# A change to a kernel

A Trainium2 kernel in raw Bass. Each change is traced through the code before it is run; then its result is given, and at the end why.

## The inputs

From the reference program:

~~~python
D_MODEL = 1024
BATCH = 1
SEQ = 256
DEPTH = 1
HG_HEADS = 4
HG_DK = 128
HG_DV = 128
HG_KEY_WIDTH = HG_HEADS * HG_DK
HG_WIDTH = HG_HEADS * HG_DV
HG_CHUNK = 64
MB_HEADS = 8
MB_DH = 64
MB_WIDTH = MB_HEADS * MB_DH
MB_BLOCK = 256
MB_TOPK = 3
MB_QCHUNK = 16
REL_BUCKETS = 32
REL_MAX_DIST = 128
N_GROUPS = 4
EXPERTS_PER_GROUP = 8
N_EXPERTS = N_GROUPS * EXPERTS_PER_GROUP
TOP_K = 2
EXPERT_HIDDEN = 512
MOE_BLOCK = 128
DN_ALPHA = (2.0 * DEPTH) ** 0.25
DN_BETA = (8.0 * DEPTH) ** -0.25
NORM_EPS = 1e-5
IN_SIZES = (HG_KEY_WIDTH, HG_KEY_WIDTH, HG_WIDTH, HG_WIDTH, MB_WIDTH, MB_WIDTH, MB_WIDTH, D_MODEL, D_MODEL)
IN_COLS = sum(IN_SIZES)
DEPTH_2 = 2
FOX_HEADS = 8
FOX_HEAD_DIM = 64
DIFF_HEADS = 4
DIFF_HEAD_DIM = 64
DIFF_V_DIM = 2 * DIFF_HEAD_DIM
FOX_WIDTH = FOX_HEADS * FOX_HEAD_DIM
DIFF_WIDTH = DIFF_HEADS * DIFF_V_DIM
MIX_WIDTH = FOX_WIDTH + DIFF_WIDTH
D_FF = 2816
Q_BLOCK = 128
ROPE_THETA = 10000.0
FFN_RES_WEIGHT = 0.5
IN_COLS_2 = int(sum(IN_SPLITS))
def setup_inputs(seed=0):
    out = dict(first_inputs(seed))
    for name, value in second_inputs(seed + 1).items():
        if name != "x":
            out[name + "_2"] = value
    return out
def setup_inputs(seed=0):
    import zlib
    import numpy as np
    out = dict(_drawn_inputs(seed))
    spreads = {}
    factors = {'lb_logits': 3.875,
     'hg_norm_g': 2.798,
     'rel_bias': 3.114,
     'b_group': 4.058,
     'b_expert': 4.35,
     'ffn1_norm_2': 4.287,
     'lambda_q1_2': 4.528,
     'diff_subln_2': 17.005,
     'ffn2_norm_2': 5.815,
     'final_norm_2': 7.493,
     'mix_norm_2': 2.973,
     'lambda_q2_2': 3.714,
     'lambda_k2_2': 3.305}
    for name, (base, spread) in spreads.items():
        noise = np.random.default_rng([zlib.crc32(name.encode()), seed]).standard_normal(out[name].shape)
        drawn = base * np.exp(spread * noise) if base else spread * noise
        out[name] = __import__('jax').numpy.asarray(drawn.astype(out[name].dtype))
    for name, factor in factors.items():
        out[name] = (out[name] * factor).astype(out[name].dtype)
    return out
~~~

## The kernel

This version passes the check below. Parts that the changes do not touch are left out, as marked.

~~~python
import math
from contextlib import ExitStack
import numpy as np
import concourse.bass as bass
from concourse import mybir
F32 = mybir.dt.float32
F32R = mybir.dt.float32r
I32 = mybir.dt.int32
ALU = mybir.AluOpType
ACT = mybir.ActivationFunctionType
AX = mybir.AxisListType
P = 128
T = 256
TT = T // P
D = 1024
KB = D // P
# ... lines 17 to 28 left out
LAYERS = 2
D_FF = 2816
# ... lines 31 to 56 left out
CONSTS = {"ident": P, "ones": P, "tri": P, "tri_strict": P, "rot": P, "band": SUB * SUB,
          "blk": P // SUB, "rev_group": GROUPS, "rev_expert": EXPERTS, "bucket": T,
          "lam_init": 2 * LAYERS}
LATE = {"cos": T, "sin": T, "causal": TT * T, "forget": LAYERS * KB * 8}
PARAMS = {"b_in": T_BLOCKS, "lb": 8, "hg_g": 4, "ln1_g": 8, "ln1_b": 8, "ln2_g": 8, "ln2_b": 8,
          "rel": 8, "final": 8, "layers": LAYERS * 29}
LAYER_PARAMS = {"ffn1": 8, "mix": 8, "ffn2": 8, "subln": 1, "lam": 4}
ROWS = {"b_router": ROUTED, "forget": LAYERS * 8}
# ... lines 65 to 76 left out
PAIRS = KB // 2
# ... lines 78 to 97 left out
def program(nc, x_in, first_w, moe_w, layer_w, consts_in, late_in, iota_in, params_in, rows_in, b_v_in, out):
    ctx = ExitStack()
    with ctx:
        def sb(name, shape, dt=F32):
            return ctx.enter_context(nc.sbuf_tensor(name, shape, dt))
        def overlaid(name, shape, before, parts, after):
# ... lines 104 to 107 left out
            if after:
                sb(f"{name}_after", [P, after])
            return first, *later
        sems = {}
        def S(name):
            if name not in sems:
                sems[name] = ctx.enter_context(nc.semaphore(name))
            return sems[name]
# ... lines 116 to 126 left out
        x_t = sb("x_t", [P, KB, T])
        h_t = sb("h_t", [P, KB, T])
        sq = sb("sq", [P, KB, T])
        stat = sb("stat", [P, 4, T])
# ... lines 131 to 143 left out
        area, h_hi, h_lo, hid_hi, hid_lo = overlaid(
            "area", [P, AREA], AREA - SPLIT,
            {"h_hi": (KB, T), "h_lo": (KB, T), "hid_hi": (2, T), "hid_lo": (2, T)}, 0)
# ... lines 147 to 164 left out
        kdec = sq[:, :, :].rearrange("p (r h) t -> p r h t", r=2)
# ... lines 166 to 168 left out
        two = carve({"xs": (KB, ASSIGNED + WIN), "ys": (KB, ASSIGNED + WIN), "mixw_t": (ASSIGNED // P, T),
                     "sg": (4 * WIN,), "hid": (4, WIN)})
        xs, ys, mixw_t = two["xs"], two["ys"], two["mixw_t"]
        before_ys = ys.rearrange("p k n -> p (k n)")
        pick, mixw, mixw_2 = (before_ys[:, TT * ASSIGNED * i:TT * ASSIGNED * (i + 1)]
                              .rearrange("p (j n) -> p j n", j=TT) for i in range(3))
        iota = before_ys[:, 3 * TT * ASSIGNED:3 * TT * ASSIGNED + ASSIGNED]
        ys_tok = area[:, 0:ASSIGNED // P * D].rearrange("p (i n) -> p i n", i=ASSIGNED // P)
        routing = probs[:, 0:2, :, :].rearrange("p r a t -> p (r a t)")
# ... lines 178 to 183 stand in the diff
        ps = [ctx.enter_context(nc.psum_tensor(f"bank{i}", [P, 512], F32)) for i in range(8)]
        ring_full = [S(f"ring_full{i}") for i in range(RING)]
        def const(name, parts=P):
            at, n = c_at[name]
            return consts[0:parts, at:at + n]
        def late(name):
            at, n = late_at[name]
            return three["late"][:, at:at + n]
# ... lines 192 to 197 left out
        def gain(name, b):
            at = l_at[name][0] + b
            return cur[:, at:at + 1]
        def halves(bank):
            return ps[bank][:, :].rearrange("p (a t) -> p a t", a=2)
        def settled(eng):
            eng.sem_inc(S("waits_passed"), 1)
# ... lines 205 to 208 left out
        def _(sp):
            def fill(n, src):
                sp.dma_start(ring[:, n % RING, :], src).then_inc(ring_full[n % RING], 16)
            def slot_of(w, at):
                return w[bass.ds(at, 1)].rearrange("a p n -> (a p) n")
            sp.dma_start(x_t[:], x_in).then_inc(S("x_loaded"), 16)
            for n in range(FIRST_SLOTS + 2 * EXPERT_SLOTS):
                if n == 1:
                    sp.dma_start(params[:], params_in).then_inc(S("params_loaded"), 16)
                    sp.dma_start(rows[:], rows_in).then_inc(S("rows_loaded"), 16)
                    sp.dma_start(b_v, b_v_in).then_inc(S("b_v_loaded"), 16)
                    sp.dma_start(consts[:], consts_in).then_inc(S("consts_loaded"), 16)
                if n >= RING and n < FIRST_SLOTS + RING - LAG:
                    sp.wait_ge(S("slot_used"), n - RING + LAG + 1)
                elif n >= RING:
                    sp.wait_ge(S("logits_done"), 1)
                fill(n, first_w[n] if n < FIRST_SLOTS else moe_w[n - FIRST_SLOTS])
            sp.wait_ge(S("meta_ready"), 1)
            with sp.Fori(0, EXPERTS // 2 - 1) as pair:
                for half in range(2):
                    before = sp.value_load(meta[0:1, bass.ds(2 * EXPERTS + 2 * pair + half + 1, 1)],
                                           min_val=1, max_val=EXPERTS + ASSIGNED // WIN)
                    for i in range(EXPERT_SLOTS):
                        if i == 0:
                            sp.wait_ge(S("down_done"), before)
                        fill(FIRST_SLOTS + EXPERT_SLOTS * half + i,
                             slot_of(moe_w, 2 * EXPERT_SLOTS * (pair + 1) + EXPERT_SLOTS * half + i))
            before = sp.value_load(meta[0:1, 3 * EXPERTS - 1:3 * EXPERTS], min_val=1,
                                   max_val=EXPERTS + ASSIGNED // WIN)
            sp.wait_ge(S("down_done"), before)
            settled(sp)
            for i, place in enumerate(RAW):
                sp.dma_start(ring[:, place, :], layer_w[i]).then_inc(layer_full[i], 16)
            with sp.Fori(0, LAYERS * LAYER_SLOTS // len(RAW) - 1) as g:
                for i, place in enumerate(RAW):
# ... lines 244 to 250 stand in the diff
        def _(pool):
            own = Chain(pool, S("pool_own"))
            pool.memset(probs[:], 0.0).then_inc(S("band_p_zero"), 1)
            pool.memset(sq[:], 0.0).then_inc(S("kdec_zero"), 1)
            own(pool.memset(bias_row[:, T:2 * T], NEG))
            pool.wait_ge(S("bias_row_ready"), 1)
            pool.dma_start(scratch, bias_row).then_inc(S("bias_stored"), 16)
            pool.wait_ge(S("bias_stored"), 16)
# ... lines 259 to 264 left out
            def attention(kind, s0, o0):
                scores, outs = attention_units(kind)
                ends = [last for last, _ in outs]
                for s, (what, c) in enumerate(scores):
                    pool.wait_ge(S("recip_ready"), s0 + s + 1)
                    settled(pool)
# ... lines 271 to 282 left out
            pool.wait_ge(S("router_in"), PAIRS)
            pool.dma_start(iota, iota_in).then_inc(S("iota_loaded"), 16)
            pool.memset(xs[:, :, ASSIGNED:], 0.0).then_inc(S("xs_zero"), 1)
            pool.wait_ge(S("x_updates"), 2 * PAIRS)
            pool.dma_start(three["late"], late_in).then_inc(S("late_loaded"), 16)
            own.restart()
            with pool.Fori(0, LAYERS) as layer:
                def norm_lo(norm):
                    for b in range(KB):
                        pool.wait_ge(S("h_hi_ready"), 3 * KB * layer + KB * (norm - 1) + b + 1)
                        settled(pool)
                        pool.tensor_tensor(h_lo[:, b, :], h_t[:, b, :], h_hi[:, b, :].bitcast(F32), ALU.subtract)\
                            .then_inc(S("h_ready"), 1)
                pool.wait_ge(S("hi_ready"), 2 * LAYER_SLOTS * layer + 1)
                settled(pool)
# ... lines 298 to 307 stand in the diff
            def arrived(n, more=0):
                pe.wait_ge(ring_full[n % RING], 16 * (n // RING + 1) + 16 * more)
                return n % RING
            def sub_product(out_ap, n0, i, moving, **flags):
                n = n0 + i // PER_SLOT
                if i % PER_SLOT == 0:
                    arrived(n)
                at = i % PER_SLOT * P
# ... lines 316 to 319 left out
            def half(bank, i, parts=P):
                return ps[bank][0:parts, i * T:(i + 1) * T]
            def column_sums(bank, src, told, n):
                for b in range(KB):
                    if b % 2 == 0:
                        pe.wait_ge(S(told), PAIRS * (n - 1) + b // 2 + 1)
                        settled(pe)
                    last = pe.matmul(half(bank, 0), ones, src[:, b, :], start=b == 0, stop=b == KB - 1)
                last.then_inc(S("sum_ready"), 1)
# ... lines 329 to 407 left out
            for u, (what, b) in enumerate(projection_units()):
# ... lines 409 to 415 left out
                if what == "t":
                    for side in range(2):
                        first = (b + side) * KB + (V_SLOTS * PER_SLOT if b >= 12 else 0)
                        for k in range(KB):
                            last = sub_product(half(u % 4, side), 0, first + k, x_t[:, k, :],
                                               start=k == 0, stop=k == KB - 1)
                else:
                    slot = arrived(4 + b)
                    for j in range(TT):
                        for k in range(KB):
                            m = pe.matmul(half(u % 4, j), x_t[:, k, j * P:(j + 1) * P],
# ... lines 427 to 444 left out
            def hg_sums():
                pe.wait_ge(S("hg_sq_ready"), 1)
                for h in range(HG_HEADS):
                    last = pe.matmul(half(6 + h // 2, h % 2), ones, sq[:, h, :], start=True, stop=True)
# ... lines 449 to 461 left out
            out_product(16, KB * KB, sq)
            column_sums(0, x_t, "x_updates", 1)
            column_sums(1, sq, "sq_ready", 1)
            for j in range(TT):
                out_ap = ps[2][:, j * ROUTED:(j + 1) * ROUTED]
                for k in range(KB):
# ... lines 468 to 470 left out
                    pe.matmul(out_ap, x_t[:, k, j * P:(j + 1) * P], ring[:, (FIRST_SLOTS - 1) % RING, at:at + ROUTED],
# ... lines 472 to 474 left out
            for j in range(TT):
                for k in range(KB):
                    last = pe.transpose(ps[4 + 2 * j + k // 4][:, k % 4 * P:(k % 4 + 1) * P],
                                        x_t[:, k, j * P:(j + 1) * P], ident)
# ... lines 479 to 513 left out
            with pe.Fori(0, EXPERTS // 2) as pair:
                for odd in range(2):
                    packed = pe.value_load(meta[0:1, bass.ds(3 * EXPERTS + 2 * pair + odd, 1)], min_val=1,
# ... lines 517 to 520 left out
                    def weight(i):
                        at = i % PER_SLOT * P
                        if i % PER_SLOT == 0:
                            arrived(n0 + i // PER_SLOT, pair)
                            settled(pe)
                        return ring[:, (n0 + i // PER_SLOT) % RING, at:at + P]
                    with pe.Fori(0, passes) as w:
# ... lines 528 to 535 left out
                        for side in range(2):
                            pe.wait_ge(S("hid_ready"), 2 * before + 2 * w + side + 1)
                            settled(pe)
                            for j in range(KB):
                                for k in range(2):
                                    last = pe.matmul(ps[2 + j // 4][:, j % 4 * WIN:(j % 4 + 1) * WIN],
                                                     weight(64 + side * 16 + j * 2 + k), two["hid"][:, 2 * side + k, :],
# ... lines 543 to 551 left out
                    last = pe.transpose(ps[b][:, k % 4 * P:(k % 4 + 1) * P], ys[:, k, i * P:(i + 1) * P], ident)
                    if k % 4 == 3:
                        last.then_inc(S("ys_tok_done"), 1)
            pe.wait_ge(S("ys_tok_copied"), 2 * (ASSIGNED // P))
            for k in range(KB):
                for i in range(ASSIGNED // P):
                    last = pe.matmul(half(4 + k // 2, k % 2), ys_tok[:, i, k * P:(k + 1) * P], mixw_t[:, i, :],
                                     start=i == 0, stop=i == ASSIGNED // P - 1)
                if k % 2:
                    last.then_inc(S("wide_done"), 1)
            column_sums(0, x_t, "x_updates", 2)
            column_sums(1, sq, "sq_ready", 2)
            def norm_sum(value):
                column_sums(0, sq, "sq_ready", 2 + value)
            def product(out_ap, a_hi, a_lo, b_hi, b_lo, start, stop, **flags):
                first = pe.matmul(out_ap, a_hi, b_hi, start=start, stop=False, **flags)
                pe.matmul(out_ap, a_hi, b_lo, start=False, stop=False, **flags)
                return first, pe.matmul(out_ap, a_lo, b_hi, start=False, stop=stop, **flags)
            def weight_product(out_ap, q, at, b_hi, b_lo, start, stop, **flags):
                return product(out_ap, w_hi[:, q % 2, at:at + P], w_lo[:, q % 2, at:at + P], b_hi, b_lo,
                               start, stop, **flags)
            with pe.Fori(0, LAYERS) as layer:
                def part_ready(q, part, g=0):
                    pe.wait_ge(S("lo_ready"), 2 * LAYER_SLOTS * layer + 2 * q + (1 if part == "A" else 2) + 16 * g)
                def streamed(out_ap, q0, i, k, last):
                    q = q0 + i // PER_SLOT
                    if i % PER_SLOT in (0, PART_A):
                        part_ready(q, "A" if i % PER_SLOT == 0 else "B")
                    m0, m = weight_product(out_ap, q, i % PER_SLOT * P, h_hi[:, k, :], h_lo[:, k, :],
# ... lines 581 to 585 left out
                def swiglu(at, f, norm):
                    def gate_up(c, g=0):
                        part_ready(at + c, "A", g)
                        pe.wait_ge(S("hid_made"), 2 * CHUNKS * layer + f * CHUNKS + c + 1 + 8 * g)
                        order = [(side, k) for side in range(2) for k in range(KB)]
                        for side, k in sorted(order, key=lambda n: n[1]) if c == 0 else order:
                            if c == 0 and side == 0:
                                norm_block(norm, k)
                            m0, m = weight_product(half(c % 4, side), at + c, (side * KB + k) * P, h_hi[:, k, :],
                                                   h_lo[:, k, :], start=side == k == 0, stop=k == KB - 1,
                                                   skip_group_check=True)
                            if side == 0 and k == 0:
                                m0.then_inc(S("a_begun"), 1)
                        m.then_inc(S("gate_up_done"), 1)
                    def down(c, g=0, first=False, last=False):
                        part_ready(at + c, "B", g)
                        pe.wait_ge(S("hid_made"), 2 * CHUNKS * layer + f * CHUNKS + c + 5 + 8 * g)
                        for j in range(KB):
                            _, m = weight_product(half(4 + j // 2, j % 2), at + c, (2 * KB + j) * P,
                                                  hid_hi[:, c % 2, :], hid_lo[:, c % 2, :],
                                                  start=first and j % 2 == 0, stop=last, skip_group_check=True)
# ... lines 607 to 612 stand in the diff
                        for i in range(RING):
                            gate_up(2 + i, g)
                            down(1 + i, g)
                    for c in range(18, CHUNKS):
                        gate_up(c)
                        down(c - 1)
# ... lines 619 to 625 stand in the diff
                    if u >= 4:
                        pe.wait_ge(S("proj_read"), FIRST_UNITS + LAYER_UNITS * layer + u - 3)
                    if u < V_SLOTS:
                        part_ready(MIX_AT + u, "A")
                        side = (MIX_AT + u) % 2
                        for j in range(TT):
                            tokens = slice(j * P, (j + 1) * P)
                            for k in range(KB):
                                if u == 0 and j == 0:
                                    norm_block(2, k)
                                cols = slice(k * VCOLS, (k + 1) * VCOLS)
                                m0, m = product(half(u % 4, j), h_hi[:, k, tokens], h_lo[:, k, tokens],
# ... lines 638 to 641 left out
                        if u == 0:
                            for j in range(TT):
                                for k in range(KB):
                                    at = late_at["forget"][0] + k * 8
                                    pe.matmul(ps[4][:, j * 8:j * 8 + 8], h_t[:, k, j * P:(j + 1) * P],
                                              three["late"][:, bass.ds(at + KB * 8 * layer, 8)], start=k == 0, stop=False)
# ... lines 648 to 677 left out
                pe.wait_ge(S("ncum_ready"), layer + 1)
                def diff_sums(i):
                    pe.wait_ge(S("od_sq_ready"), 2 * layer + i + 1)
                    for h in (2 * i, 2 * i + 1):
                        m = pe.matmul(half(6 + i, h % 2), ones, sq[:, h, :], start=True, stop=True)
                    m.then_inc(S("od_sum_ready"), 1)
                attention("layer", 8 + 16 * layer, 8 + 12 * layer, {10: lambda: diff_sums(0), 14: lambda: diff_sums(1)})
                pe.wait_ge(S("mix_in_ready"), 4 * layer + 4)
                for j in range(KB):
# ... lines 687 to 693 stand in the diff
        for s in range(1, 6):
            MIX_STEPS.setdefault(V_SLOTS + s * PER_SLOT // 16 - 1, []).append(MIX_AT + V_SLOTS + s)
        def over_chunks(eng, body):
            body(0, 0)
            body(1, 0)
            with eng.Fori(0, 2) as g:
                for i in range(RING):
                    body(2 + i, RING * g)
# ... lines 702 to 704 left out
        def _(act):
            own = Chain(act, S("act_own"))
            def root(name, value, out_ap, in_ap, told):
                act.wait_ge(S(name), value)
                act.activation(out_ap, in_ap, ACT.Sqrt).then_inc(S(told), 1)
            def squares(waited, value):
                for p in range(PAIRS):
                    act.wait_ge(S(waited), PAIRS * (value - 1) + p + 1)
                    settled(act)
                    pair = slice(2 * p, 2 * p + 2)
                    act.activation(sq[:, pair, :], x_t[:, pair, :], ACT.Square).then_inc(S("sq_ready"), 1)
            def layer_norm(n, b, told):
                squares("centred", n)
                root("var_ready", n, stat[:, 2, :], stat[:, 1, :], "std_ready")
                for k in range(KB):
                    act.wait_ge(S("scaled"), KB * (n - 1) + k + 1)
                    m = act.activation(x_t[:, k, :], x_t[:, k, :], ACT.Identity, bias=param(b, k))
# ... lines 722 to 745 left out
            for u, (what, b0) in enumerate(projection_units()):
# ... lines 747 to 749 left out
                for side in range(2 if what == "t" else 0):
                    b = b0 + side
                    src, by = ps[u % 4][:, side * T:(side + 1) * T], param("b_in", b)
                    if b < 4:
                        m = act.activation(q_hg[:, b, :], src, ACT.Silu, bias=by)
                    elif b < 8:
                        act.activation(f_hg[:, b - 4, :], src, ACT.Sigmoid, bias=by)
                        m = act.activation(k_hg[:, b - 4, :], src, ACT.Sigmoid, bias=negb[:, b - 4:b - 3], scale=-1.0)
                    elif b < 12:
                        m = act.activation(g_hg[:, b - 8, :], src, ACT.Silu, bias=by)
# ... lines 760 to 762 left out
                    elif b < 20:
                        m = act.activation(mk[:, b - 16, :], src, ACT.Identity, bias=by)
                    else:
                        m = act.activation(gates[:, b - 20, :], src, ACT.Sigmoid, bias=by)
                m.then_inc(S("proj_read"), 1)
            act.wait_ge(S("hg_o_ready"), 1)
            for i in range(2):
                act.activation(sq[:, 2 * i:2 * i + 2, :], halves(6 + i), ACT.Square)
                m = act.copy(grow[:, 2 * i:2 * i + 2, :], halves(6 + i))
            m.then_inc(S("hg_sq_ready"), 1)
            attention("moba", 0, 0,
                      {3: lambda: root("hg_var_ready", 1, sq[:, 4:8, :], sq[:, 4:8, :], "hg_std_ready")})
# ... lines 775 to 790 left out
            with act.Fori(0, EXPERTS) as e:
# ... lines 792 to 794 left out
                with act.Fori(0, passes) as w:
                    for side in range(2):
                        act.wait_ge(S("up_done"), 2 * before + 2 * w + side + 1)
                        act.activation(two["sg"][:, side * T:(side + 1) * T], ps[side][:, 0:T], ACT.Silu)\
                            .then_inc(S("moe_silu"), 1)
            for n in range(2 * (ASSIGNED // P)):
                act.wait_ge(S("ys_tok_done"), n + 1)
                i, k = n // 2, n % 2
# ... lines 803 to 817 stand in the diff
                    act.wait_ge(layer_full[q % 4], 16 * (LAYER_SLOTS // 4) * layer + 16 * (q // 4 + 1) + 4 * more)
                settled(act)
                act.copy(w_hi[:, q % 2, lo:hi], ring[:, RAW[q % 4], lo:hi]).then_inc(S("hi_ready"), counts)
            def split_step(layer, q, more=0):
                act.wait_ge(S("a_begun"), LAYER_SLOTS * layer + q + 1 + more)
                token_major = MIX_AT <= q < MIX_AT + V_SLOTS
                if not token_major:
                    hi_part(layer, q, "B", more)
                if q < LAYER_SLOTS - 1:
                    hi_part(layer, q + 1, "A", more, 2 if token_major else 1)
            def swiglu(layer, f):
# ... lines 829 to 846 stand in the diff
                    if u < V_SLOTS:
                        m = act.copy(vtok[:, :, u * VCOLS:(u + 1) * VCOLS], halves(u % 4))
                    else:
                        b = 2 * (u - V_SLOTS)
                        m = act.activation(qk[:, b:b + 2, :], halves(u % 4), ACT.Copy,
                                           scale=DH ** -0.5 if b % 8 < 4 else 1.0)
                    m.then_inc(S("proj_read"), 1)
                    if u == 1:
# ... lines 855 to 862 left out
                def diff_squares(i):
                    act.wait_ge(S("o_copied"), 8 + 12 * layer + 2 * i + 2)
                    act.activation(sq[:, 2 * i:2 * i + 2, :], od[:, 2 * i:2 * i + 2, :], ACT.Square)\
                        .then_inc(S("od_sq_ready"), 1)
                def diff_root(i):
                    v = sq[:, 4 + 2 * i:6 + 2 * i, :]
                    root("od_var_ready", 2 * layer + i + 1, v, v, "od_std_ready")
                def mixed_hi(waited, value, lo, hi):
                    act.wait_ge(S(waited), value)
                    settled(act)
                    act.copy(h_hi[:, lo:hi, :], h_t[:, lo:hi, :]).then_inc(S("mix_hi_ready"), 1)
                attention("layer", 8 + 16 * layer, 8 + 12 * layer,
                          {9: lambda: diff_squares(0), 11: lambda: diff_root(0),
                           13: lambda: diff_squares(1), 15: lambda: diff_root(1),
                           17: lambda: mixed_hi("o_copied", 8 + 12 * layer + 8, 0, 2),
                           18: lambda: mixed_hi("diff_made", layer + 1, 4, 8)})
                mixed_hi("o_copied", 8 + 12 * layer + 10, 2, 3)
# ... lines 880 to 889 stand in the diff
            tt, ts, stt = dve.tensor_tensor, dve.tensor_scalar, dve.scalar_tensor_tensor
            def over(a, n, where=1):
                v = a.unsqueeze(where)
                return v.to_broadcast([*v.shape[:where], n, *v.shape[where + 1:]])
            def attention(kind, s0, o0, extra=None):
                scores, outs = attention_units(kind)
                def scores_in(s):
                    what, h = scores[s]
# ... lines 898 to 901 left out
                    settled(dve)
# ... lines 903 to 921 left out
                def output(o):
                    what, h = outs[o][1]
                    dve.wait_ge(S("o_ready"), o0 + o + 1)
                    if what == "d":
                        dst, po, w = od[:, h, :], 0, P
# ... lines 927 to 929 left out
                    dve.tensor_copy(dst, ps[4 + o % 2][po:po + w, 0:T]).then_inc(S("o_copied"), 1)
                for s in range(len(scores) + OUTPUT):
                    if s < len(scores):
                        scores_in(s)
                    if 1 <= s <= len(scores):
                        reciprocals(s - 1)
                    for o, (end, _) in enumerate(outs):
                        if end == s - OUTPUT:
# ... lines 938 to 944 stand in the diff
                    xb, pb = x_t[:, 2 * b:2 * b + 2, :], halves(4 + b)
                    if by == 1.0:
                        m = stt(xb, xb, x_by, pb, ALU.mult, ALU.add)
# ... lines 948 to 953 stand in the diff
                dve.wait_ge(S("std_ready"), 2 + value)
                own(dve.reciprocal(stat[:, 3, :], stat[:, 2, :]))
            def norm(value, gain_of):
                rms_stat(value)
                for b in range(KB):
                    stt(h_t[:, b, :], x_t[:, b, :], gain_of(b), stat[:, 3, :], ALU.mult, ALU.mult)\
                        .then_inc(S("h_made"), 1)
            def lo_part(layer, q, part, more=0, counts=1):
                lo, hi = (0, PART_A * P) if part == "A" else (PART_A * P, SLOT)
                dve.wait_ge(S("hi_ready"), 2 * LAYER_SLOTS * layer + 2 * q + (1 if part == "A" else 2) + 2 * more)
                settled(dve)
                tt(w_lo[:, q % 2, lo:hi], ring[:, RAW[q % 4], lo:hi], w_hi[:, q % 2, lo:hi].bitcast(F32),
                   ALU.subtract).then_inc(S("lo_ready"), counts)
            def split_step(layer, q, more=0):
# ... lines 968 to 970 left out
                if q < LAYER_SLOTS - 1:
                    lo_part(layer, q + 1, "A", more, 2 if token_major else 1)
            def layer_norm(n, g):
                dve.wait_ge(S("x_updates"), PAIRS * n)
                dve.wait_ge(S("sum_ready"), 2 * n - 1)
                own(ts(stat[:, 0, :], ps[0][:, 0:T], 1.0 / D, None, ALU.mult))
                for p in range(PAIRS):
                    pair = x_t[:, 2 * p:2 * p + 2, :]
                    tt(pair, pair, over(stat[:, 0, :], 2), ALU.subtract).then_inc(S("centred"), 1)
                dve.wait_ge(S("sum_ready"), 2 * n)
                ts(stat[:, 1, :], ps[1][:, 0:T], 1.0 / D, EPS, ALU.mult, ALU.add).then_inc(S("var_ready"), 1)
                dve.wait_ge(S("std_ready"), n)
                own(dve.reciprocal(stat[:, 3, :], stat[:, 2, :]))
                for k in range(KB):
                    stt(x_t[:, k, :], x_t[:, k, :], param(g, k), stat[:, 3, :], ALU.mult, ALU.mult)\
# ... lines 986 to 989 left out
            tt(lbs[:, 4:8], l0, lbs[:, 0:4], ALU.subtract)
            tt(lbs[:, 8:12], l1, lbs[:, 0:4], ALU.subtract).then_inc(S("lb_shifted"), 1)
# ... lines 992 to 1035 left out
            for i in range(1, NSUB):
# ... lines 1037 to 1045 left out
                if i == 1:
# ... lines 1047 to 1050 left out
                    intra = stat[:, :, :].rearrange("p a (b t) -> p (a b t)", t=SUB)\
# ... lines 1052 to 1059 left out
            flat = stat[:, :, :].rearrange("p a t -> p (a t)").rearrange("p (h j t) -> p h j t", h=4, j=TT)
# ... lines 1061 to 1064 left out
            def hg_variance():
                dve.wait_ge(S("hg_sum_ready"), 1)
                for i in range(2):
                    m = ts(sq[:, 4 + 2 * i:6 + 2 * i, :], halves(6 + i), 1.0 / P, EPS, ALU.mult, ALU.add)
                m.then_inc(S("hg_var_ready"), 1)
            def hg_norm(h):
                if h == 0:
                    dve.wait_ge(S("hg_std_ready"), 1)
                own(dve.reciprocal(sq[:, 4 + h, :], sq[:, 4 + h, :]))
                own(tt(grow[:, h, :], grow[:, h, :], sq[:, 4 + h, :], ALU.mult))
                own.mark(stt(h_t[:, h, :], grow[:, h, :], param("hg_g", h), g_hg[:, h, :], ALU.mult, ALU.mult))
# ... lines 1076 to 1079 left out
            for j in range(KB):
                dve.wait_ge(S("ab_done"), j + 1)
                own(tt(sq[:, j, :], ps[j % 4][:, 0:T], gates[:, j, :], ALU.mult))
                own(tt(stat[:, j % 2, :], ps[j % 4][:, T:2 * T], gates[:, KB + j, :], ALU.mult))
                tt(sq[:, j, :], sq[:, j, :], stat[:, j % 2, :], ALU.add).then_inc(S("mixed_ready"), 1)
            residual(1, ALPHA, 1.0)
# ... lines 1086 to 1105 left out
            tt(shifted, lg, over(gmax, GROUPS, 2), ALU.subtract).then_inc(S("group_shifted"), 1)
# ... lines 1107 to 1114 left out
            own(stt(masked, e1, 3.0 * NEG, masked, ALU.mult, ALU.add))
            own(dve.tensor_reduce(top2, masked, AX.X, ALU.max))
            tt(second, top2, top1, ALU.subtract).then_inc(S("second_shifted"), 1)
# ... lines 1118 to 1136 left out
            own(stt(packed, starts_f, 64.0, before_f, ALU.mult, ALU.add))
            own(stt(packed, packed, 4.0, passes_f, ALU.mult, ALU.add))
# ... lines 1139 to 1146 left out
            for j in range(TT):
                p1, p2 = pos1[:, j:j + 1], pos2[:, j:j + 1]
                own(ts(pick[:, j, :], iota, p1, None, ALU.is_equal))
                m = stt(pick[:, j, :], iota, p2, pick[:, j, :], ALU.is_equal, ALU.add)
# ... lines 1151 to 1162 left out
            with dve.Fori(0, EXPERTS) as e:
# ... lines 1164 to 1167 left out
                with dve.Fori(0, passes_r) as w:
                    at = nc.s_assert_within(start + WIN * w, 0, ASSIGNED,
                                            skip_runtime_bounds_check_because="it begins at an assigned token")
                    for side in range(2):
                        dve.wait_ge(S("moe_silu"), 2 * before + 2 * w + side + 1)
                        tt(two["hid"][:, 2 * side:2 * side + 2, :],
                           two["sg"][:, side * T:(side + 1) * T].rearrange("p (k n) -> p k n", k=2),
# ... lines 1175 to 1179 left out
                                            ps[2 + half][:, :].rearrange("p (k n) -> p k n", k=4))
                    m.then_inc(S("ys_written"), 1)
            dve.memset(lams[:, 7:8], 0.0).then_inc(S("moe_done"), 1)
            residual(2, ALPHA, 1.0)
            layer_norm(2, "ln2_g")
            dve.sem_inc(S("hid_made"), 4)
            dve.wait_ge(S("late_loaded"), 16)
            def swiglu(layer, f):
                at = FFN2_AT * f
# ... lines 1189 to 1198 stand in the diff
                    dve.wait_ge(S("hid_hi_made"), n + 1)
                    settled(dve)
                    tt(hid_lo[:, c % 2, :], hid, hid_hi[:, c % 2, :].bitcast(F32), ALU.subtract)\
                        .then_inc(S("hid_made"), 1)
# ... lines 1203 to 1219 stand in the diff
                split_step(layer, MIX_AT)
                dve.wait_ge(S("forget_done"), layer + 1)
                z = ffs[:, 0, :, :]
                own(dve.tensor_copy(z, ps[4][:, 0:TT * 8].rearrange("p (j n) -> p j n", j=TT)))
                stt(ffs[:, 1, :, :], z, -1.0, z, ALU.mult, ALU.min).then_inc(S("forget_shifted"), 1)
                split_step(layer, MIX_AT + 1)
                dve.wait_ge(S("forget_log"), layer + 1)
                stt(ffs[:, 5, :, :], z, 0.0, ffs[:, 4, :, :], ALU.min, ALU.subtract).then_inc(S("log_f_ready"), 1)
                def rope(r):
                    dve.wait_ge(S("rotated"), 4 * layer + r + 1)
                    pair = qk[:, 2 * r:2 * r + 2, :]
                    turned = rotated[:, r % 2, :, :]
                    own.mark(tt(turned, halves(6 + r % 2), over(late("sin"), 2), ALU.mult))
                    own(tt(pair, pair, over(late("cos"), 2), ALU.mult))
                    tt(pair, pair, turned, ALU.add).then_inc(S("rope_done"), 1)
# ... lines 1235 to 1242 left out
                own(stt(lams[:, 4:5], lams[:, 3:4], cur[:, l_n:l_n + 1], lams[:, 2:3], ALU.subtract, ALU.subtract))
                def diff_variance(i):
                    dve.wait_ge(S("od_sum_ready"), 2 * layer + i + 1)
                    ts(sq[:, 4 + 2 * i:6 + 2 * i, :], halves(6 + i), 1.0 / P, EPS, ALU.mult, ALU.add)\
                        .then_inc(S("od_var_ready"), 1)
                def diff_norm(h):
                    if h % 2 == 0:
                        dve.wait_ge(S("od_std_ready"), 2 * layer + h // 2 + 1)
                        settled(dve)
                    own(dve.reciprocal(sq[:, 4 + h, :], sq[:, 4 + h, :]))
                    own(tt(od[:, h, :], od[:, h, :], sq[:, 4 + h, :], ALU.mult))
                    m = ts(h_t[:, 4 + h, :], od[:, h, :], gain("subln", 0), cur[:, l_n + 1:l_n + 2], ALU.mult, ALU.mult)
# ... lines 1255 to 1258 left out
                def mixed_lo(n, lo, hi):
                    dve.wait_ge(S("mix_hi_ready"), 4 * layer + n)
                    settled(dve)
                    tt(h_lo[:, lo:hi, :], h_t[:, lo:hi, :], h_hi[:, lo:hi, :].bitcast(F32), ALU.subtract)\
                        .then_inc(S("mix_in_ready"), 1)
                attention("layer", 8 + 16 * layer, 8 + 12 * layer,
                          {10: lambda: diff_variance(0), 11: lambda: diff_norm(0), 12: lambda: diff_norm(1),
                           14: lambda: diff_variance(1), 16: lambda: diff_norm(2), 17: lambda: diff_norm(3),
                           18: lambda: mixed_lo(1, 0, 2), 19: lambda: mixed_lo(2, 4, 8)})
                own.wait()
                mixed_lo(3, 2, 3)
# ... lines 1270 to 1277 stand in the diff
            norm(3 * LAYERS + 1, lambda b: param("final", b))
def constant_tables():
    idx = np.arange(P)
    t = np.arange(T)
    bucket = np.arange(T, dtype=np.int64)
    half = BUCKETS // 2
    d = np.maximum(bucket, 1).astype(np.float32)
    log_part = half + (np.log(d / np.float32(half)) / np.float32(math.log(MAX_DIST / half))
# ... lines 1286 to 1295 left out
    init = [0.8 - 0.6 * math.exp(-0.3 * n) for n in range(LAYERS)]
# ... lines 1297 to 1331 left out
def layouts(i):
# ... lines 1333 to 1348 left out
    for e in range(EXPERTS):
        up, down = sub_blocks(i["w_gate_up"][0, e]), sub_blocks(i["w_down"][0, e])
        moe_w[4 * e:4 * e + 4] = slots(flat(up[:, 0:2], up[:, 4:6], up[:, 2:4], up[:, 6:8],
                                            down[:, :, 0:2], down[:, :, 2:4]), 4)
    layer_w = np.empty((LAYERS * LAYER_SLOTS, P, SLOT), np.float32)
    for n in range(LAYERS):
        at_n = n * LAYER_SLOTS
        for first, name in ((0, "ffn1"), (FFN2_AT, "ffn2")):
            gu, down = i[f"{name}_w_gate_up_2"][n], i[f"{name}_w_down_2"][n]
            gate, up = sub_blocks(gu[:, :D_FF]), sub_blocks(gu[:, D_FF:])
            for c in range(CHUNKS):
                layer_w[at_n + first + c] = flat(gate[:, c], up[:, c], down[c * P:(c + 1) * P])
        w2 = i["w_in_2"][n]
        fq, fk, fv, _, dq, dk, dv = np.split(w2, np.cumsum([512, 512, 512, 8, 512, 512]), axis=1)
# ... lines 1363 to 1370 left out
    for n in range(LAYERS):
# ... lines 1372 to 1384 left out
    late = np.concatenate([late] + [i["w_in_2"][n][:, FORGET].reshape(KB, P, 8).transpose(1, 0, 2).reshape(P, -1)
                                    for n in range(LAYERS)], axis=1)
# ... lines 1387 to 1400 left out
~~~

## The check

Each version is built for the chip and then run in the instruction-level simulator with its race detector on. The run must end, and the outputs must be finite and agree with the reference within bounds. A version can fail by a data race, a semaphore race, a deadlock, NaN or inf, wrong values, a read of memory that it has not written, or a refusal by the build. The simulator fills memory that was never written with NaN and refuses most reads of bytes that still belong to an earlier tile.

## Change 1, to the kernel above

~~~diff
--- before.py
+++ after.py
@@ -178,6 +178,7 @@
         counts_t = probs[0:EXPERTS, 2, :, :].rearrange("p a t -> p (a t)")
         three = carve({"qk": (16, T), "rot": (2, 2, T), "od": (4, T), "ncum": (T,), "sg": (2, T),
                        "hid": (2, T), "late": (late_n,)}, AREA - SPLIT)
+        three["gate"], three["up"] = three["od"][:, 0:2, :], three["od"][:, 2:4, :]
         qk, od, ncum, rotated = three["qk"], three["od"], three["ncum"], three["rot"]
         scratch = nc.dram_tensor("bias_rows_dram", [8, 2 * T], F32, kind="Internal").ap()
         copies = nc.dram_tensor("bias_copies_dram", [P, MB_HEADS * 2 * T], F32, kind="Internal").ap()
@@ -244,7 +245,7 @@
                     sp.wait_ge(S("lo_ready"), 2 * len(RAW) * g + 2 * i + 2)
                     sp.dma_start(ring[:, place, :], slot_of(layer_w, len(RAW) * (g + 1) + i))\
                         .then_inc(layer_full[i], 16)
-            sp.wait_ge(S("h_made"), KB * (3 * LAYERS + 1))
+            sp.wait_ge(S("h_made"), KB * (LAYERS + 1))
             sp.dma_start(out, h_t[:]).then_inc(S("stored"), 16)
             sp.wait_ge(S("stored"), 16)
         @block.gpsimd
@@ -298,10 +299,8 @@
                 part = slice(0, PART_A * P)
                 pool.tensor_tensor(w_lo[:, 0, part], ring[:, RAW[0], part], w_hi[:, 0, part].bitcast(F32),
                                    ALU.subtract).then_inc(S("lo_ready"), 1)
-                norm_lo(1)
                 norm_lo(2)
                 attention("layer", 8 + 16 * layer, 8 + 12 * layer)
-                norm_lo(3)
                 own.restart()
         @block.tensor
         def _(pe):
@@ -607,6 +606,7 @@
                             if last and j % 2:
                                 m.then_inc(S("wide_done"), 1)
                     gate_up(0)
+                    norm_sum(3 * layer + norm)
                     gate_up(1)
                     down(0, first=True)
                     with pe.Fori(0, 2) as g:
@@ -619,7 +619,6 @@
                     down(CHUNKS - 1, last=True)
                 def norm_block(norm, k):
                     pe.wait_ge(S("h_ready"), KB * 3 * layer + KB * (norm - 1) + k + 1)
-                norm_sum(3 * layer + 1)
                 swiglu(0, 0, 1)
                 norm_sum(3 * layer + 2)
                 for u in range(LAYER_UNITS):
@@ -687,7 +686,6 @@
                     for k in range(KB):
                         streamed(half(4 + j // 2, j % 2), MIX_AT + V_SLOTS, (16 + j) * KB + k, k,
                                  "wide_done" if j % 2 and k == KB - 1 else None)
-                norm_sum(3 * layer + 3)
                 swiglu(FFN2_AT, 1, 3)
             norm_sum(3 * LAYERS + 1)
         MIX_STEPS = {u: [MIX_AT + u + 1] for u in range(V_SLOTS)}
@@ -803,15 +801,20 @@
                 act.copy(ys_tok[:, i, k * 512:(k + 1) * 512], ps[2 * (i % 2) + k][:, :])\
                     .then_inc(S("ys_tok_copied"), 1)
             layer_norm(2, "ln2_b", "x_updates")
-            def norm(value, split=True, first_slot_of=None):
+            def norm(value, made=None):
                 squares("x_updates", 2 + value)
-                if first_slot_of is not None:
-                    hi_part(first_slot_of, 0, "A")
                 root("var_ready", 2 + value, stat[:, 2, :], stat[:, 1, :], "std_ready")
-                for b in range(KB if split else 0):
-                    act.wait_ge(S("h_made"), KB * (value - 1) + b + 1)
+                for b in range(KB if made is not None else 0):
+                    act.wait_ge(S("h_made"), KB * made + b + 1)
                     settled(act)
                     act.copy(h_hi[:, b, :], h_t[:, b, :]).then_inc(S("h_hi_ready"), 1)
+            def late_norm(value, name):
+                for b in range(KB):
+                    if b % 2 == 0:
+                        act.wait_ge(S("x_updates"), PAIRS * (1 + value) + b // 2 + 1)
+                        settled(act)
+                    act.mul(h_hi[:, b, :], x_t[:, b, :], gain(name, b)).then_inc(S("h_hi_ready"), 1)
+                squares("x_updates", 2 + value)
             def hi_part(layer, q, part, more=0, counts=1):
                 lo, hi = (0, PART_A * P) if part == "A" else (PART_A * P, SLOT)
                 if part == "A":
@@ -829,18 +832,23 @@
                 at = FFN2_AT * f
                 def gate(c, more):
                     n = 2 * CHUNKS * layer + CHUNKS * f + c + more
-                    act.wait_ge(S("gate_up_done"), n + 1)
+                    act.wait_ge(S("gate_scaled"), n + 1)
                     act.wait_ge(S("hid_made"), n + 3)
-                    act.activation(three["sg"][:, c % 2, :], ps[c % 4][:, 0:T], ACT.Silu).then_inc(S("silu_done"), 1)
+                    settled(act)
+                    act.activation(three["sg"][:, c % 2, :], three["gate"][:, c % 2, :], ACT.Silu)\
+                        .then_inc(S("silu_done"), 1)
                     if c < CHUNKS - 1:
                         split_step(layer, at + c + 1, more)
                 split_step(layer, at)
+                root("var_ready", 2 + 3 * layer + 2 * f + 1, stat[:, 2, :], stat[:, 1, :], "std_ready")
                 over_chunks(act, gate)
             own.restart()
             with act.Fori(0, LAYERS) as layer:
-                norm(3 * layer + 1, first_slot_of=layer)
+                hi_part(layer, 0, "A")
+                act.wait_ge(S("gains_ready"), layer + 1)
+                late_norm(3 * layer + 1, "ffn1")
                 swiglu(layer, 0)
-                norm(3 * layer + 2)
+                norm(3 * layer + 2, layer)
                 split_step(layer, MIX_AT)
                 for u in range(LAYER_UNITS):
                     act.wait_ge(S("proj_done"), FIRST_UNITS + LAYER_UNITS * layer + u + 1)
@@ -880,10 +888,10 @@
                 mixed_hi("o_copied", 8 + 12 * layer + 12, 3, 4)
                 split_step(layer, MIX_AT + V_SLOTS + 6)
                 split_step(layer, MIX_AT + V_SLOTS + 7)
-                norm(3 * layer + 3)
+                late_norm(3 * layer + 3, "ffn2")
                 swiglu(layer, 1)
                 own.restart()
-            norm(3 * LAYERS + 1, split=False)
+            norm(3 * LAYERS + 1)
         @block.vector
         def _(dve):
             own = Chain(dve, S("dve_own"))
@@ -938,7 +946,7 @@
                             output(o)
                     if extra and s in extra:
                         extra[s]()
-            def residual(value, x_by, by):
+            def residual(value, x_by, by, after=None):
                 for b in range(PAIRS):
                     dve.wait_ge(S("wide_done"), PAIRS * (value - 1) + b + 1)
                     settled(dve)
@@ -948,6 +956,18 @@
                     else:
                         m = stt(xb, pb, by, xb, ALU.mult, ALU.add)
                     m.then_inc(S("x_updates"), 1)
+                    if after and b:
+                        after(b - 1)
+                if after:
+                    after(PAIRS - 1)
+            def late_lo(layer, norm, name):
+                def pair(p):
+                    for b in (2 * p, 2 * p + 1):
+                        dve.wait_ge(S("h_hi_ready"), 3 * KB * layer + KB * (norm - 1) + b + 1)
+                        settled(dve)
+                        stt(h_lo[:, b, :], x_t[:, b, :], gain(name, b), h_hi[:, b, :].bitcast(F32),
+                            ALU.mult, ALU.subtract).then_inc(S("h_ready"), 1)
+                return pair
             def rms_stat(value, bank=0):
                 dve.wait_ge(S("sum_ready"), 4 + value)
                 ts(stat[:, 1, :], ps[bank][:, 0:T], 1.0 / D, EPS, ALU.mult, ALU.add).then_inc(S("var_ready"), 1)
@@ -1189,10 +1209,16 @@
                 def hidden(c, more):
                     n = 2 * CHUNKS * layer + CHUNKS * f + c + more
                     hid = three["hid"][:, c % 2, :]
-                    dve.wait_ge(S("silu_done"), n + 1)
+                    gate, up, by = three["gate"][:, c % 2, :], three["up"][:, c % 2, :], stat[:, 3, :]
+                    dve.wait_ge(S("gate_up_done"), n + 1)
                     dve.wait_ge(S("hid_made"), n + 3)
                     settled(dve)
-                    tt(hid, three["sg"][:, c % 2, :], ps[c % 4][:, T:2 * T], ALU.mult).then_inc(S("hid_whole"), 1)
+                    tt(gate, ps[c % 4][:, 0:T], by, ALU.mult).then_inc(S("gate_scaled"), 1)
+                    tt(up, ps[c % 4][:, T:2 * T], by, ALU.mult).then_inc(S("up_scaled"), 1)
+                    dve.wait_ge(S("up_scaled"), n + 1)
+                    dve.wait_ge(S("silu_done"), n + 1)
+                    settled(dve)
+                    tt(hid, three["sg"][:, c % 2, :], up, ALU.mult).then_inc(S("hid_whole"), 1)
                     dve.wait_ge(S("hid_whole"), n + 1)
                     settled(dve)
                     dve.tensor_copy(hid_hi[:, c % 2, :], hid).then_inc(S("hid_hi_made"), 1)
@@ -1203,17 +1229,22 @@
                     if c < CHUNKS - 1:
                         split_step(layer, at + c + 1, more)
                 split_step(layer, at)
+                rms_stat(3 * layer + 2 * f + 1)
                 over_chunks(dve, hidden)
             own.restart()
             with dve.Fori(0, LAYERS) as layer:
                 own.mark(dve.tensor_copy(cur[:, 0:l_n], params[:, bass.ds(p_at["layers"][0] + l_n * layer, l_n)]))
                 own(dve.tensor_copy(cur[:, l_n:l_n + 2], consts[:, bass.ds(c_at["lam_init"][0] + 2 * layer, 2)]))
+                dve.sem_inc(S("gains_ready"), 1)
                 at = l_at["lam"][0]
                 for i in range(2):
                     m = tt(lams[0:DH, i:i + 1], cur[0:DH, at + 2 * i:at + 2 * i + 1],
                            cur[0:DH, at + 2 * i + 1:at + 2 * i + 2], ALU.mult)
                 m.then_inc(S("lam_ready"), 1)
-                norm(3 * layer + 1, lambda b: gain("ffn1", b))
+                first_lo = late_lo(layer, 1, "ffn1")
+                for p in range(PAIRS):
+                    dve.wait_ge(S("x_updates"), PAIRS * (2 + 3 * layer) + p + 1)
+                    first_lo(p)
                 swiglu(layer, 0)
                 residual(3 + 3 * layer, 1.0, 0.5)
                 norm(3 * layer + 2, lambda b: gain("mix", b))
@@ -1270,8 +1301,7 @@
                 mixed_lo(4, 3, 4)
                 split_step(layer, MIX_AT + V_SLOTS + 6)
                 split_step(layer, MIX_AT + V_SLOTS + 7)
-                residual(4 + 3 * layer, 1.0, 1.0)
-                norm(3 * layer + 3, lambda b: gain("ffn2", b))
+                residual(4 + 3 * layer, 1.0, 1.0, late_lo(layer, 3, "ffn2"))
                 swiglu(layer, 1)
                 residual(5 + 3 * layer, 1.0, 0.5)
                 own.restart()
~~~

### Trace

1. Inventory in diff order.
   - `three["gate"]`, `three["up"]`: two halves of `od`, each (2,T).
   - SP: final `h_made` becomes KB*(LAYERS+1).
   - Pool: `norm_lo(1)` and `norm_lo(3)` go.
   - PE: `norm_sum` moves into `swiglu`, after `gate_up(0)`; the two outer calls go.
   - ACT: `norm(value, made)`; new `late_norm` writes `h_hi = x_t*gain`, then `sq`; `gate` reads scaled SBUF; the root moves into `swiglu`; `hi_part(layer,0,"A")` comes first in the layer.
   - DVE: `residual(..., after)`, new `late_lo` writes `h_lo`, increments `h_ready`; `rms_stat` in `swiglu`; `gate_scaled`, `up_scaled`, `gains_ready` are new.

2. `gate`/`up` alias. `od` is written by attention outputs, normalised by DVE, and squared by ACT. FFN1 finishes (residual 3) before attention writes `od`. FFN2's first write follows `residual(4)`, hence PE's output product, hence `mix_in_ready` and every `od` read. Slices `[:, 0:2, :]` fit (4,T). DVE writes them before ACT reads (`gate_scaled`) and before its own product (`up_scaled`). Reuse at chunk c+2: DVE passed `silu_done` for c before `hid`, so ACT has read `gate`. Closed.

3. `h_made`: only `norm` increments it, 8 per call, called with 3*layer+2 and the final one. Layer 0 gives 8, layer 1 16, final 24 = 8*(2+1), matching SP. ACT waits `KB*made+b+1`: 1..8, then 9..16. Closed.

4. `h_hi_ready`/`h_ready`: per layer ACT adds 8 (`late_norm`), 8 (`norm`), 8 (`late_norm`). Pool's `norm_lo(2)` waits 24*layer+8+b+1; `late_lo` with norm 1 and 3 waits offsets 0 and 16. `h_ready` therefore climbs 8, 16, 24, as `norm_block` expects. No deadlock here.

5. `x_updates`: `first_lo` waits 4*(2+3*layer)+p+1: 9..12 in layer 0, 21..24 in layer 1. `late_norm(1)` waits PAIRS*2+1 = 9 too, and `late_norm(4)` waits 21. Two residuals and layer norm 2 supply the first 12, three residuals per layer the rest. `gains_ready` is incremented after the copies into `cur`, the second through `own(...)`; the body of `Chain` is left out. ACT waits layer+1.

6. Does the delayed statistic deadlock? PE runs `gate_up(0)` with no need of stat, then `norm_sum` needs `sq_ready` from ACT's `late_norm`, which precedes ACT's `split_step`. DVE's `rms_stat` needs `sum_ready`, ACT's root needs `var_ready` from DVE. `gate_up(1)` needs slot at+1 part A, split in `split_step(layer, at)` before both. The chain ends; it does not cycle.

7. Which bank takes the sum? `norm_sum` calls `column_sums(0, sq, ...)`, which writes `half(0, 0)` = `ps[0][:, 0:256]`. `gate_up(0)` wrote gate to `half(c % 4, 0)` with c=0, the same columns. The sum now comes after it, with `start=b == 0`, before DVE reads the gate. DVE passes `sum_ready` in `rms_stat` before `hidden(0)` reads `ps[0][:, 0:T]`, so it reads the column sum as chunk 0's gate. The up half was finished, and on the skill's PSUM page `first_mm` clears bits, not data, so it survives. PE to PE in issue order, then a semaphore to DVE: ordered, finite, wrong. The output comparison would find this only when the run has ended.

8. Removed waits: formerly `h_hi` for norm 3 was written after `h_made`, thus after `std_ready`, after `sum_ready`, after PE's sum, which PE issued behind its whole output product. Now `late_norm(3)` needs only `x_updates` 4*(1+value)+b//2+1 with value 3*layer+3. In layer 0, b=0 waits 17, which is the first pair of `residual(4)`. That pair waits `wide_done` 4*3+1 = 13, which PE raises at `if j % 2 and k == KB - 1`, that is at j=1, k=7.

9. PE still has j=2..7, and each `streamed(half(4 + j // 2, j % 2), ..., k, ...)` passes `h_hi[:, k, :], h_lo[:, k, :]` for k=0..7. So `h_hi[:, 0, :]` is read again at every later j. Does another ACT wait cover it? ACT comes from `split_step(layer, MIX_AT + V_SLOTS + 7)`, waiting `a_begun` q+1. `PER_SLOT` is 24 by layout (8 gate, 8 up, 8 down blocks), so slot 7 begins at i=168 = (16+5)*8: j=5, k=0. The increment line in `streamed` is left out; at best it shows j=5 begun. Reads of `h_hi[:, 0, :]` at j=6 and j=7 remain. `hi_part` printed lines wait only on `layer_full`, then copy.

10. Could DVE close it? DVE's `split_step` is partly left out; its printed `lo_part` waits are on `hi_ready`, an ACT signal, not on PE's finish. `part_ready` before slot 7 part B makes PE wait for DVE, the reverse direction. So `act.mul(h_hi[:, 0, :], ...)` and PE's j=7, k=0 read have no order. Pairs 1 and 2 (`wide_done` 14, 15, at j=3 and j=5) are no better; only b=6,7, on the fourth pair, are covered.

11. `late_lo` likewise: `after(0)` runs once pair 1 has been added, `wide_done` 14, j=3. It writes `h_lo[:, 0, :]` while PE's `a_hi, b_lo` matmuls for j=6,7 may still read it. The skill's overview calls unsynchronised access by independent engines a real hazard. Same fault, second buffer.

12. Does norm 1 of layer 1 suffer alike? `wide_done` there comes from `down(CHUNKS - 1, last=True)`; the last `h_hi` read is in `gate_up(21)`, earlier in PE's queue, and matmuls complete in order. Safe. Early `hi_part(layer,0,"A")` in layer 1: the last `a_begun` follows the previous chunk's part A reads, and its part B is not overwritten. Safe for the bytes. Pool's earlier `lo_ready` increment follows ACT's `gate_scaled` wait, issued behind DVE's last split.

13. Ranking. The overwritten gate in bank 0 is certain but surfaces only in the final comparison. The `h_hi`/`h_lo` overwrite happens in layer 0's output product, has no ordering on any printed line, and would be reported during the run. Physical overlap may be narrow, as ACT first does two weight splits, but missing order is enough for the detector. A data race is therefore the likely first failure, with wrong values behind it.

Verdict before the run: it fails with a data race (chance of passing: 2 in 100).

### Result

The version failed with a data race.

~~~text
RaceCondition: Single-core race (core 0)
WRITE(h_hi) without proper synchronization with prior op READ(h_hi) which is PE instruction #6516, but this WRITE is only synchronized with PE instructions through #6466.
Prior Instruction I-4558 :  PE Matmult out=[dt.float32@bank7_set+256:[[512, 128], [1, 256]]] in=[dt.float32r@h_hi_set:[[2048, 128], [1, 256]], dt.float32r@w_lo_set+5120:[[6144, 128], [1, 128]]] start_tensor_calc=False stop_tensor_calc=False tile_size=(128, 128) tile_position=(0, 0) 
Current Instruction I-6892 : ACT Activation out=[dt.float32r@h_hi_set:[[2048, 128], [1, 256]]] in=[dt.float32@x_t_set:[[2048, 128], [1, 256]], 0, dt.float32@cur_set+16:[[31, 128], [1, 1]], 0] func=ActivationFunctionType.Identity  update:S[h_hi_ready]++1
~~~

## Trying a fix

Steps 8 and 9 found it: ACT #I-6892 is `late_norm`'s write of `h_hi` block 0; I-4558 is PE's `bank7` product, #6516, past the covered #6466. ACT needs the last `wide_done`, which also orders `h_lo` (step 11). Step 7's overwritten gate needs another bank.

~~~diff
--- before.py
+++ after.py
@@ -607,5 +607,5 @@
                                 m.then_inc(S("wide_done"), 1)
                     gate_up(0)
-                    norm_sum(3 * layer + norm)
+                    column_sums(2, sq, "sq_ready", 2 + 3 * layer + norm)
                     gate_up(1)
                     down(0, first=True)
@@ -810,4 +810,5 @@
                     act.copy(h_hi[:, b, :], h_t[:, b, :]).then_inc(S("h_hi_ready"), 1)
             def late_norm(value, name):
+                act.wait_ge(S("wide_done"), PAIRS * (1 + value))
                 for b in range(KB):
                     if b % 2 == 0:
@@ -1230,5 +1231,5 @@
                         split_step(layer, at + c + 1, more)
                 split_step(layer, at)
-                rms_stat(3 * layer + 2 * f + 1)
+                rms_stat(3 * layer + 2 * f + 1, 2)
                 over_chunks(dve, hidden)
             own.restart()
~~~

In layer 0 ACT now waits for `wide_done` 16 before norm 3, and DVE inherits that through `h_hi_ready`. PE reaches 16 without norm 3, so no cycle forms. Bank 2 is idle until `gate_up(2)`, which follows `down(0)` and its wait for `hid_made`, hence DVE's read of the sum. The remaining risk is another missing order in layer 1, where the next layer's first split now starts earlier, or in a left-out line. Chance of passing: 80 in 100.

The patched version passed the check.

The run confirms the `wide_done` wait and the move to bank 2 together, neither alone; the patched version was not run on a chip. The race is cured, with more order than needed: `late_norm` also serves norm 1, which is safe without the wait by step 12. At norm 3, `after(0)` now also holds DVE's later residual pairs until PE finishes. Waiting just before norm 3's call would spare norm 1.

## Why change 1 failed

The deciding rule is the message's: a write must be synchronised with the prior read. The signal for an output pair before the last does not give that order, because every output column rereads all blocks. A chip is exposed too: the Trainium skill's overview calls unsynchronised access by independent engines a real hazard.

Before the change, the chain of step 8 protected both split buffers, and PE summed before `gate_up(0)`. The second fault's rule is that a result in PSUM must be read before another product takes its columns. Ordering the sum after the gate does not preserve the gate.

The trace in hindsight. The trace's verdict was right. Steps 8 and 9 decided it: the first pair's signal comes at j=1, block 0 is reread up to j=7, and `a_begun` covers j=5 at best.

Step 9 rested on the left-out increment in `streamed`; the gap of 50 between the message's two PE numbers supports its reading, since 50 matmuls run from the third of i=184 back to the first of i=168. Step 10 rested partly on the left-out lines of DVE's `split_step`; the message bears it out, since by any route the write is synchronised with PE only through the lower number. Step 5 rested on `Chain`, which the message does not settle.

The second fault, step 7's sum over chunk 0's gate, lies earlier in PE's program, in layer 0's first `swiglu`, but the first run ended before the output comparison that could show it. No run showed it alone. The `h_lo` race of step 11 was not reported either; in the patched version `late_lo` inherits the new order through `h_hi_ready`.

To carry over. When a normalised operand is written straight from a residual update, and no longer after a later statistic, check that some chain of waits orders the write after the last matmul that reads the old operand; a semaphore for an output pair before the last does not show this if every output column rereads all blocks.
